# A change to a kernel

A Trainium2 kernel in raw Bass. Each change is traced through the code before it is run; then its result is given, and at the end why.

## The inputs

From the reference program:

~~~python
D_MODEL = 1024
BATCH = 1
SEQ = 256
DEPTH = 2
CHUNK = 64
D_A = D_MODEL // 2
S5_H = 16
S5_G = D_A // S5_H
S5_P = 64
DT_MIN = 1e-3
DT_MAX = 1e-1
D_B = D_MODEL - D_A
POOL_WINDOWS = (2, 4, 8, 16)
POOL_GROUPS = len(POOL_WINDOWS)
POOL_C = D_B // POOL_GROUPS
SB_HEADS = 16
SB_HEAD_DIM = D_MODEL // SB_HEADS
SB_BLOCK = 128
N_EXPERTS = 16
N_EXPERT_GROUPS = 4
EXPERTS_PER_GROUP = N_EXPERTS // N_EXPERT_GROUPS
TOP_K = 2
D_EXPERT = 512
PLE_DIM = 256
DEEPNORM_ALPHA = (2 * DEPTH) ** 0.25
DEEPNORM_BETA = (8 * DEPTH) ** -0.25
LN_EPS = 1e-5
N_EVEN = (DEPTH + 1) // 2
N_ODD = DEPTH // 2
F32 = jnp.float32
DEPTH_2 = 4
N_MIXERS = 3
N_CONV_LAYERS = (DEPTH_2 + 2) // 3
N_LRU_LAYERS = (DEPTH_2 + 1) // 3
N_MLA_LAYERS = DEPTH_2 // 3
CONV_WIDTH = 3
LRU_WIDTH = 1280
LRU_BLOCKS = 10
LRU_BLOCK_W = LRU_WIDTH // LRU_BLOCKS
LRU_CONV_WIDTH = 4
LRU_C = 8.0
MLA_HEADS = 8
Q_LORA_RANK = 384
KV_LORA_RANK = 256
QK_NOPE_DIM = 128
QK_ROPE_DIM = 64
V_HEAD_DIM = 128
Q_BLOCK = 128
def setup_inputs(seed=0):
    out = dict(first_inputs(seed))
    for name, value in second_inputs(seed + 1).items():
        if name != "x":
            out[name + "_2"] = value
    return out
def setup_inputs(seed=0):
    import zlib
    import numpy as np
    out = dict(_drawn_inputs(seed))
    spreads = {}
    factors = {'s5_lambda_re': 8.0,
     's5_c_im': 2.755,
     'lru_conv_b_2': 8.0,
     'lru_gate_a_b_2': 8.0,
     'lru_gate_x_b_2': 8.0,
     'mla_q_norm_2': 8.0,
     'mla_kv_norm_2': 8.0,
     'mla_qn_norm_2': 8.0,
     'mla_qr_norm_2': 8.0,
     'mla_kn_norm_2': 8.0,
     'mla_kr_norm_2': 8.0}
    for name, (base, spread) in spreads.items():
        noise = np.random.default_rng([zlib.crc32(name.encode()), seed]).standard_normal(out[name].shape)
        drawn = base * np.exp(spread * noise) if base else spread * noise
        out[name] = jnp.asarray(drawn.astype(out[name].dtype))
    for name, factor in factors.items():
        out[name] = (out[name] * factor).astype(out[name].dtype)
    return out
~~~

## The kernel

This version passes the check below. Parts that the changes do not touch are left out, as marked.

~~~python
import math
import concourse.bass as bass
import numpy as np
from concourse import mybir
from contextlib import ExitStack
from itertools import groupby
F32 = mybir.dt.float32
F32R = mybir.dt.float32r
BF16 = mybir.dt.bfloat16
I32 = mybir.dt.int32
ACT = mybir.ActivationFunctionType
ALU = mybir.AluOpType
AX = mybir.AxisListType
D = 1024
T = 256
P = 128
KC = D // P
TT = T // P
HALF = D // 2
BLOCKS_PER_TILE = 8
SLAB = 4
SLABS_PER_TILE = BLOCKS_PER_TILE // SLAB
TILE = BLOCKS_PER_TILE * P
RING = 6
LEAD = 4
RAW_TILES = 15
N_EXPERTS = 16
GROUPS = 4
# ... lines 29 to 31 left out
EXPERT_TILES = 12
MOE_FIRST = 10
D_EXPERT = 512
D_FF = 2816
# ... lines 36 to 44 left out
STAGES = [("s5",), ("moe", 0), ("sb",), ("moe", 1), ("conv", 0), ("ffn", 0), ("lru",), ("ffn", 1),
# ... lines 46 to 64 left out
    starts, at = [], 0
# ... lines 66 to 97 left out
        self.new, self.count, self.last = {}, {}, None
    def __getitem__(self, name):
        return self.semaphores[name]
    def next(self, name, *index, tile=None):
        self.last = name
        self.count[name] = self.count.get(name, 0) + 1
        self.new[(name,) + index] = self.count[name]
        if tile is not None:
            self.new["tile", tile] = (name, self.count[name])
        return 1
    def at(self, name, *index):
        return self.known[(name,) + index] if self.known else 1
# ... lines 110 to 114 left out
def build(nc, dram, columns, stages, known):
    starts, n_tiles = stream_plan(stages)
    ctx = ExitStack()
    with ctx:
        def sb(name, shape, dtype=F32):
            return ctx.enter_context(nc.sbuf_tensor(name, shape, dtype))
        def sem(name):
            return ctx.enter_context(nc.semaphore(name))
# ... lines 123 to 125 left out
        w_hi = sb("w_hi", [P, RING, TILE], F32R)
        w_lo = sb("w_lo", [P, RING, TILE], F32R)
# ... lines 128 to 130 left out
        x_hi = sb("x_hi", [P, KC, T], F32R)
        x_lo = sb("x_lo", [P, KC, T], F32R)
# ... lines 133 to 160 left out
        psum = [ctx.enter_context(nc.psum_tensor(f"bank{i}", [P, 2 * T], F32)) for i in range(8)]
        Q, Y = psum[:4], psum[4:]
        raw_in = [sem(f"raw_in{i}") for i in range(RING)]
# ... lines 164 to 174 left out
        did = {who: Did({name: sem(f"{who}_{name.replace(' ', '_')}") for name in names},
                        known and known[who]) for who, names in SIGNALS.items()}
        pe_did, act_did, dve_did, pool_did = did["pe"], did["act"], did["dve"], did["pool"]
# ... lines 178 to 187 left out
        def column(name, i=0, n=1):
            at = columns[name] + i
            return par[:, at:at + n]
# ... lines 191 to 198 left out
        def tokens(tt):
            return slice(tt * P, (tt + 1) * P)
        def half_of(half):
            return slice(half * HALF, (half + 1) * HALF)
# ... lines 203 to 213 left out
        act_at, dve_at, pe_at = Stream(), Stream(), Stream()
        def splits(n):
            return n + 1 - RAW_TILES
        def weights_ready(pe, n):
            if n < RAW_TILES:
                pe.wait_ge(raw_in[n % RING], 16 * (n // RING + 1))
            else:
                pe.wait_ge(lo_done, splits(n))
        def split_hi(act, tiles=2):
            for n in range(act_at.tile, min(act_at.tile + tiles, n_tiles)):
                act.wait_ge(raw_in[n % RING], 16 * (n // RING + 1))
                if n >= RING:
                    used, count = pe_did.tile(n - RING)
                    act.wait_ge(used, count)
                nc.scalar.activation(w_hi[:, n % RING, :], raw[:, n % RING, :], ACT.Copy).then_inc(hi_done, 1)
                act_at.tile = n + 1
        def split_lo(dve, tiles=2):
            for n in range(dve_at.tile, min(dve_at.tile + tiles, n_tiles)):
                dve.wait_ge(hi_done, splits(n))
                nc.vector.tensor_tensor(w_lo[:, n % RING, :], raw[:, n % RING, :],
                                        w_hi[:, n % RING, :].bitcast(F32), ALU.subtract).then_inc(lo_done, 1)
                dve_at.tile = n + 1
        def lead_of(st):
            return (starts + [n_tiles])[st] + LEAD
# ... lines 238 to 242 left out
        def slab_of(t, b):
            s = slice(b * P, (b + SLAB) * P)
            return w_hi[:, t % RING, s], w_lo[:, t % RING, s]
        def three(out, hi, lo, xh, xl, start, stop, shared=False):
# ... lines 247 to 249 left out
        def three_by_token(out, xh, xl, slab, start, stop):
            hi, lo = slab
            nc.tensor.matmul(out, xh, hi, start=start, stop=False)
            nc.tensor.matmul(out, xh, lo, start=False, stop=False)
            return nc.tensor.matmul(out, xl, hi, start=False, stop=stop)
        def next_block(pe):
            t, b = divmod(pe_at.block, BLOCKS_PER_TILE)
            if b == 0:
                weights_ready(pe, t)
            pe_at.block += 1
            return t, b
        def signal_product(last, result, t, b):
            tile = t if b == BLOCKS_PER_TILE - 1 else None
            if result:
                last.then_inc(pe_did[result[0]], pe_did.next(*result, tile=tile))
            elif tile is not None:
                last.then_inc(pe_did["tile"], pe_did.next("tile", tile=tile))
        def product(pe, n_out, ks, xh, xl, out, fill, ready=None, claim=True):
            for n in range(n_out):
                for k in range(ks):
# ... lines 270 to 272 left out
                    hi, lo = block_of(t, b)
# ... lines 274 to 283 left out
        def before(pe, b):
            for who, label in drained.pop(number(b), []):
                pe.wait_ge(did[who][label[0]], did[who].at(*label))
        def after(b, *users):
            drained[number(b)] = list(users)
# ... lines 289 to 304 left out
        def newton_dve(dve, v, r, scratch, label=None):
# ... lines 306 to 308 left out
            if label is None:
                link(dve, "dve", last)
            else:
                last.then_inc(dve_did[label[0]], dve_did.next(*label))
                dve.wait_ge(dve_did[label[0]], dve_did.at(*label))
        square_sum, mean_square, rstd_tok, newton_tok = (norm[:, 2 * i:2 * i + 2] for i in range(4))
# ... lines 315 to 320 stand in the diff
            if kind(st + 1) == "raw":
# ... lines 322 to 335 stand in the diff
                for tt in range(TT):
                    if c % 4 == 0:
                        pe.wait_ge(dve_did["x"], dve_did.at("x", st, tt, c // 4))
# ... lines 339 to 344 stand in the diff
                nc.scalar.preload_act_table_set("natural_log_exp_and_others")
                for tt in range(TT):
                    if tt == 0:
                        split_hi(act, late[0])
                    act.wait_ge(dve_did["mean"], dve_did.at("mean", st, tt))
                    link(act, "act", nc.scalar.activation(hidden_buf[:, 4 * tt:4 * tt + 4, :].rearrange("p a t -> p (a t)"), x[:, tt, :], ACT.Square,
                                                          bias=minus_mean[:, tt:tt + 1], accum_out=row_square[:, tt:tt + 1]))
                    link(act, "act", nc.scalar.activation(ln_rstd[:, tt:tt + 1], row_square[:, tt:tt + 1], ACT.Ln,
# ... lines 353 to 361 stand in the diff
                    for q in range(2):
# ... lines 363 to 368 stand in the diff
                    act.wait_ge(pe_did["x turned"], pe_did.at("x turned", st, c))
                    nc.scalar.activation(x_hi[:, c, :], psum[c][:, 0:T], ACT.Copy, scale=column(name, at + c)).then_inc(
                        act_did["x_hi"], act_did.next("x_hi", st, c))
                square_x(act, st, 0)
                square_x(act, st, 1)
        def square_x(act, st, tt):
            for half in range(2):
                act.wait_ge(dve_did["x"], dve_did.at("x", st, tt, half))
# ... lines 377 to 382 stand in the diff
            if stages[st][0] in LN_STAGES:
                spare = Q if kind(st + 1) == "raw" else Y
                def add_z(tt, half):
                    dve.wait_ge(pe_did["y"], pe_did.at("y", st, tt, half))
                    part = x[:, tt, half_of(half)]
                    if st == 0 and tt + half == 0:
                        dve.wait_ge(x_in, 16)
                    nc.vector.scalar_tensor_tensor(part, part, 1.0 if stages[st][0] == "moe" else ALPHA, Y[2 * tt + half][:, :], ALU.mult, ALU.add,
                                                   accum_out=row_sum[:, tt, half:half + 1]).then_inc(dve_did["z"], dve_did.next("z", st, tt, half))
                def mean(tt):
                    for half in range(2):
                        dve.wait_ge(dve_did["z"], dve_did.at("z", st, tt, half))
                    nc.vector.tensor_scalar(minus_mean[:, tt:tt + 1], row_sum[:, tt, 0:1], row_sum[:, tt, 1:2], -1.0 / D, ALU.add, ALU.mult).then_inc(
                        dve_did["mean"], dve_did.next("mean", st, tt))
                def center(tt):
                    dve.wait_ge(dve_did["mean"], dve_did.at("mean", st, tt))
                    if tt == 0:
                        dve.wait_ge(ln_in, 16 * (1 + sum(s[0] in LN_STAGES for s in stages[:st])))
                    for half in range(2):
                        last = nc.vector.scalar_tensor_tensor(spare[2 * tt + half][:, :], x[:, tt, half_of(half)], minus_mean[:, tt:tt + 1],
                                                              ln_rows[:, 0, half_of(half)], ALU.add, ALU.mult)
                    last.then_inc(dve_did["scaled"], dve_did.next("scaled", st, tt))
                def finish(tt):
                    dve.wait_ge(act_did["seed"], act_did.at("seed", st, tt))
                    link(dve, "dve", nc.vector.tensor_scalar(ln_var[:, tt:tt + 1], row_square[:, tt:tt + 1], 1.0 / D, LN_EPS, ALU.mult, ALU.add))
                    newton_dve(dve, ln_var[:, tt:tt + 1], ln_rstd[:, tt:tt + 1], ln_tmp[:, tt:tt + 1])
                    dve.wait_ge(dve_did["scaled"], dve_did.at("scaled", st, tt))
                    for half in range(2):
                        nc.vector.scalar_tensor_tensor(x[:, tt, half_of(half)], spare[2 * tt + half][:, :], ln_rstd[:, tt:tt + 1],
                                                       ln_rows[:, 1, half_of(half)], ALU.mult, ALU.add).then_inc(
                            dve_did["x"], dve_did.next("x", st, tt, half))
                if stages[st][0] == "moe":
# ... lines 415 to 418 left out
                    add_z(1, 1)
                    mean(1)
# ... lines 421 to 426 stand in the diff
                    add_z(0, 1)
                    mean(0)
                    center(0)
                    split_lo(dve, late[0])
# ... lines 431 to 436 left out
            else:
                for tt in range(TT):
                    for half in range(2):
                        dve.wait_ge(pe_did["y"], pe_did.at("y", st, tt, half))
                        part = x[:, tt, half_of(half)]
                        nc.vector.tensor_tensor(part, part, Y[2 * tt + half][:, :], ALU.add).then_inc(
                            dve_did["x"], dve_did.next("x", st, tt, half))
            nxt = kind(st + 1)
# ... lines 445 to 455 stand in the diff
                dve.wait_ge(act_did["x_hi"], act_did.at("x_hi", st, c))
                name, at = gain(st + 1)
                nc.vector.scalar_tensor_tensor(x_lo[:, c, :], psum[c][:, 0:T], column(name, at + c),
                                               x_hi[:, c, :].bitcast(F32), ALU.mult, ALU.subtract).then_inc(
                    dve_did["x_lo"], dve_did.next("x_lo", st, c))
            split_lo(dve, late[1])
        def four(b):
            return b[:, :].rearrange("p (c t) -> p c t", t=P)
        def chunks_of(ap, tt, q):
            return ap[:, 4 * q:4 * q + 4, tokens(tt)]
        def input_ready(pe, st, tiles=range(TT)):
            def ready(k):
                if st and kind(st) == "raw":
                    if k % 4 == 0:
                        for tt in tiles:
                            pe.wait_ge(dve_did["x_lo"], dve_did.at("x_lo", st - 1, tt, k // 4))
                elif st:
                    pe.wait_ge(dve_did["x_lo"], dve_did.at("x_lo", st - 1, k))
                elif k % 2 == 0:
                    pe.wait_ge(dve_did["x_lo"], dve_did.at("x_lo", st - 1, k // 2))
            return ready
# ... lines 477 to 480 left out
        def rms_dve(dve, st):
            dve.wait_ge(act_did["x squared"], act_did.at("x squared", st - 1, TT - 1))
            nc.vector.tensor_scalar(mean_square, square_sum, 1.0 / D, NORM_EPS, ALU.mult, ALU.add).then_inc(
# ... lines 484 to 490 left out
                last = nc.tensor.matmul(b[:, tokens(tt)], rstd_tok[:, tt:tt + 1].to_broadcast([P, P]), column("ident", 0, P),
                                        start=True, stop=True)
            last.then_inc(pe_did["rstd spread"], pe_did.next("rstd spread", st))
            after(b, ("dve", ("rstd copy", st)))
        def spread_dve(dve, st, b):
            dve.wait_ge(pe_did["rstd spread"], pe_did.at("rstd spread", st))
            nc.vector.tensor_copy(rstd[:, :], b[:, 0:T]).then_inc(dve_did["rstd copy"], dve_did.next("rstd copy", st))
            dve.wait_ge(dve_did["rstd copy"], dve_did.at("rstd copy", st))
# ... lines 499 to 533 left out
                            mm = nc.tensor.transpose(bank(H3[j])[:, c % 2, tokens(tt)], hidden[:, tt, c * P:(c + 1) * P], column("ident", 0, P))
# ... lines 535 to 628 left out
        def ffn_dve(dve, st):
# ... lines 630 to 642 left out
            def rest_of_h(u):
                for j in range(widths[u] // (2 * P)):
                    dve.wait_ge(act_did["h_hi"], act_did.at("h_hi", st, u, j))
                    nc.vector.tensor_tensor(pair(h_lo, j), bank(H3[j]), pair(h_hi, j).bitcast(F32), ALU.subtract).then_inc(
# ... lines 647 to 676 left out
        def ple_pe(pe, st, half):
            li = stages[st][1]
            assert pe_at.block == (starts[st] + half) * BLOCKS_PER_TILE
            for n in (starts[st] + half,):
                pe_at.block += BLOCKS_PER_TILE
                weights_ready(pe, n)
                pe.wait_ge(dve_did["start lo"], dve_did.at("start lo", "p"))
# ... lines 684 to 691 left out
        def moe_pe(pe, st):
            logits = Q[0][:, 0:2 * TT * N_EXPERTS].rearrange("p (t j e) -> p t j e", t=TT, j=2)
            before(pe, Q[0])
            pe.wait_ge(dve_did["start lo"], dve_did.at("start lo", "router"))
# ... lines 696 to 723 left out
        def moe_act(act, st):
            def tanh_of_gate(half):
                for tt in range(TT):
                    act.wait_ge(pe_did["ple gate"], pe_did.at("ple gate", st, half, tt))
                    nc.scalar.activation(ple_tanh[:, tt, half_of(half)], Q[2 * (1 - half) + tt][:, :], ACT.Tanh, scale=0.5).then_inc(
# ... lines 729 to 734 left out
            for tt in range(TT):
                nc.scalar.activation(x_rows_hi[:, tt, :], x[:, tt, :], ACT.Copy).then_inc(act_did["x_hi"], act_did.next("x_hi", st, "rows", tt))
# ... lines 737 to 746 left out
            for i in range(4):
                act.wait_ge(pe_did["gathered"], pe_did.at("gathered", st, i))
                nc.scalar.activation(pair(x_hi, i), bank(Q[i]), ACT.Copy).then_inc(act_did["xg_hi"], act_did.next("xg_hi", st, i))
# ... lines 750 to 765 left out
        def gather_pe(pe, st):
# ... lines 767 to 780 left out
                        last = nc.tensor.transpose(bank(Q[(2, 3, 1)[i]])[:, j % 2, tokens(tt)], slots[:, tt, j * P:(j + 1) * P], column("ident", 0, P))
                last.then_inc(pe_did["gathered"], pe_did.next("gathered", st, "turned", i))
                after(Q[(2, 3, 1)[i]], ("act", ("xg_hi", st, "turned", i)))
            for i in range(4):
                before(pe, Q[i])
                for c in (2 * i, 2 * i + 1):
                    for tt in range(TT):
                        if i == 0:
                            pe.wait_ge(dve_did["x_lo"], dve_did.at("x_lo", st, "rows", tt))
# ... lines 790 to 807 left out
        def router_dve(dve):
            dve.wait_ge(act_did["start hi"], act_did.at("start hi", "router"))
            nc.vector.tensor_tensor(rw[:, :, 1, :], column("router_w", 0, KC * N_EXPERTS).rearrange("p (k e) -> p k e", e=N_EXPERTS),
                                    rw[:, :, 0, :].bitcast(F32), ALU.subtract).then_inc(dve_did["start lo"], dve_did.next("start lo", "router"))
# ... lines 812 to 868 left out
            v(nc.vector.tensor_tensor(table, column("places", 0, 32).rearrange("p (a b) -> p a b", b=GROUPS),
                                      big.unsqueeze(1).to_broadcast([P, 2 * GROUPS, GROUPS]), ALU.mult))
# ... lines 871 to 899 left out
        def experts_pe(pe, st):
# ... lines 901 to 906 left out
            def up(u, part, banks, label):
                pos, e, visits = UNITS[u]
                for first in (4 * part, 4 * part + 2):
                    n = take_tile()
                    for tt in range(visits):
                        if first == 0:
                            before(pe, banks[tt])
                        for j in range(SLABS_PER_TILE):
# ... lines 915 to 919 left out
                            xh, xl = input_of(pos, tt, k)
# ... lines 921 to 934 left out
                        mm = nc.tensor.transpose(at, hidden[:, tt, c * P:(c + 1) * P], column("ident", 0, P))
# ... lines 936 to 939 left out
            def down(u, half):
                pos, e, visits = UNITS[u]
                for first in (0, 2):
                    n = take_tile()
                    if first == 0 or visits == TT:
                        pe.wait_ge(dve_did["h_lo"], dve_did.at("h_lo", st, u, first // 2))
# ... lines 946 to 959 left out
            def scatter(pos, half):
                parts = range(TT if pos == 0 else 1)
# ... lines 962 to 1053 left out
        def experts_dve(dve, st):
# ... lines 1055 to 1064 left out
            def rest_of_h(u):
                visits = UNITS[u][2]
                for j in range(visits):
                    dve.wait_ge(act_did["h_hi"], act_did.at("h_hi", st, u, j))
                    nc.vector.tensor_tensor(h_part(h_lo, u, j), turned(H3[j], visits), h_part(h_hi, u, j).bitcast(F32), ALU.subtract).then_inc(
                        dve_did["h_lo"], dve_did.next("h_lo", st, u, j))
            def rest_of_y(pos, half):
                for tt in range(TT if pos == 0 else 1):
                    dve.wait_ge(act_did["y_hi"], act_did.at("y_hi", st, pos, tt, half))
                    at = y_slot(pos, tt, half)
                    nc.vector.tensor_tensor(y_lo[:, at, :], y_bank(pos, tt, half)[:, :], y_hi[:, at, :].bitcast(F32), ALU.subtract).then_inc(
# ... lines 1076 to 1101 left out
        def outer_pe(pe, st, ks, k_first, k_last, held=0, behind_first=None):
            slabs = []
# ... lines 1104 to 1109 left out
            by_token = tiles[-held:] if held else []
# ... lines 1111 to 1205 left out
        def rest_of_c(dve, st, i, src):
            dve.wait_ge(act_did["c_hi"], act_did.at("c_hi", st, i))
            nc.vector.tensor_tensor(pair(c_lo, i), src, pair(c_hi, i).bitcast(F32), ALU.subtract).then_inc(
# ... lines 1209 to 1236 left out
        def conv_dve(dve, st):
# ... lines 1238 to 1271 left out
            for _ in range(3):
# ... lines 1273 to 1277 left out
        sb_v = region(4096, 2, D)
        sb_log = region(6144, 2, 2, WIDE)
        sb_soft = region(7680, 2, 2, WIDE)
# ... lines 1281 to 1309 stand in the diff
                heads = (2 * c, 2 * c + 1)
                for h_ in heads:
                    before(pe, sb_bank(h_))
                if c == 0:
                    pe.wait_ge(act_did["q"], act_did.at("q", st, 3))
                    pe.wait_ge(dve_did["k"], dve_did.at("k", st, 7))
                for cols, keys, queries in ((FIRST, slice(0, P), slice(0, T)), (LATER, slice(P, T), slice(P, T))):
                    for h_ in heads:
                        r = sb_rows(h_)
                        last = nc.tensor.matmul(sb_bank(h_)[:, cols], sb_k[r, c, keys], sb_q[r, c, queries], start=cols is FIRST, stop=True,
                                                skip_group_check=True)
                last.then_inc(pe_did["scores"], pe_did.next("scores", st, c))
# ... lines 1322 to 1330 left out
            def values(c):
                b = psum[c // 2 % 2]
                if c % 2 == 0:
                    before(pe, b)
                pe.wait_ge(dve_did["weights"], dve_did.at("weights", st, c))
                if c == 0:
                    pe.wait_ge(dve_did["v copy"], dve_did.at("v copy", st, 3))
                for cols, tile, queries in ((FIRST, 0, slice(0, T)), (LATER, 1, slice(P, T))):
                    for h_ in (2 * c, 2 * c + 1):
                        last = nc.tensor.matmul(bank(b)[sb_rows(h_), c % 2, queries], sb_v[:, tile, h_ * SB_DIM:(h_ + 1) * SB_DIM],
                                                sb_w[:, c % 2, h_ % 2, cols], start=tile == 0, stop=tile == 1, skip_group_check=True)
# ... lines 1342 to 1351 stand in the diff
                if c < SB_PAIRS:
                    scores(c)
                log_weights(c - 2)
                values(c - 3)
            outer_pe(pe, st, range(KC), 0, KC - 1, 4, lambda: values(SB_PAIRS - 1))
        def sb_act(act, st):
            def logs(c):
                first = sb_log[:, c % 2, 0, :]
                both = sb_log[:, c % 2, :, :].rearrange("p j a -> p (j a)")
                act.wait_ge(pe_did["scores"], pe_did.at("scores", st, c))
                if c > 1:
                    act.wait_ge(dve_did["softplus"], dve_did.at("softplus", st, c - 2))
                link(act, "act", nc.scalar.activation(first, sb_bank(2 * c)[:, 0:WIDE], ACT.Abs))
# ... lines 1365 to 1376 stand in the diff
                logs(c)
                split_hi(act)
            for c in range(2, SB_PAIRS + 2):
# ... lines 1380 to 1393 left out
        def sb_dve(dve, st):
            strict = column("strict", 0, T).unsqueeze(1).to_broadcast([P, 2, T])
            def magnitude(c):
                dve.wait_ge(pe_did["scores"], pe_did.at("scores", st, c))
                nc.vector.tensor_scalar(sb_log[:, c % 2, 1, :].bitcast(mybir.dt.int32), sb_bank(2 * c + 1)[:, 0:WIDE].bitcast(mybir.dt.int32), 0x7FFFFFFF, None, ALU.bitwise_and).then_inc(
                    dve_did["magnitude"], dve_did.next("magnitude", st, c))
            def softplus(c):
# ... lines 1401 to 1403 left out
                for h_ in (2 * c, 2 * c + 1):
                    last = nc.vector.scalar_tensor_tensor(sb_soft[:, c % 2, h_ % 2, :], sb_bank(h_)[:, 0:WIDE], 0.0, sb_log[:, c % 2, h_ % 2, :],
                                                          ALU.max, ALU.add)
# ... lines 1407 to 1433 stand in the diff
                if 2 < c < SB_PAIRS + 1:
                    softplus(c - 1)
                diagonal = sb_w[:, c % 2, :, DIAGONAL]
# ... lines 1437 to 1459 left out
        def lru_pe(pe, st):
# ... lines 1461 to 1467 left out
            def inner(g):
                pe.wait_ge(dve_did["inner lo"], dve_did.at("inner lo", st, g))
                for j, name in enumerate(("r", "i")):
                    b = lru_inner_bank(g, j)
                    before(pe, b)
                    for n in range(2):
                        t, place = next_block(pe)
                        hi, lo = block_of(t, place)
# ... lines 1476 to 1497 left out
        def lru_act(act, st):
            def first_tap(g):
# ... lines 1500 to 1503 left out
                last.then_inc(act_did["inner hi"], act_did.next("inner hi", st, "first tap", g))
# ... lines 1505 to 1598 left out
        def lru_dve(dve, st):
# ... lines 1600 to 1605 left out
            def taps(g):
                dve.wait_ge(dve_did["rec"], dve_did.at("rec", st, g))
                dve.wait_ge(act_did["inner hi"], act_did.at("inner hi", st, "first tap", g))
# ... lines 1609 to 1615 left out
            def inner_lo(g):
                dve.wait_ge(act_did["inner hi"], act_did.at("inner hi", st, g))
                nc.vector.tensor_tensor(pair(c_lo, g), pair(lru_x, g), pair(c_hi, g).bitcast(F32), ALU.subtract).then_inc(
# ... lines 1619 to 1743 left out
        GROUPS_OF_HEADS = {"k0": (3, 2), "k1": (3, 2), "r": (0, 3), "n0": (0, 3), "n1": (0, 3), "v0": (3, 2), "v1": (3, 2)}
# ... lines 1745 to 1751 left out
        def head_stat(ap, g, tt):
            at, n = HEAD_STATS["k" if g[0] == "k" else g]
            n //= 2
            first = at + tt * n + (4 if g == "k1" else 0)
# ... lines 1756 to 1759 left out
        def mla_pe(pe, st):
# ... lines 1761 to 1764 left out
            for part, first, count in (("a", 0, 2), ("a", 2, 2), ("b", 0, 4), ("a", 4, 2), ("a", 6, 2), ("b", 4, 4)):
# ... lines 1766 to 1769 left out
                for tt in range(TT):
                    out = (Q[tt] if part == "a" else Q[2 + tt])[:, 0:width]
                    for j in range(count):
                        k, cols = first + j, slice(j * width, (j + 1) * width)
# ... lines 1774 to 1793 left out
                        last = nc.tensor.transpose(bank(Y[i])[:, n, tokens(tt)], latent[:, tt, c * P:(c + 1) * P], column("ident", 0, P))
                last.then_inc(pe_did["latent turned"], pe_did.next("latent turned", st, i))
                after(Y[i], ("dve", ("latent lo", st, i)))
            def heads(g):
                first, ks = GROUPS_OF_HEADS[g]
# ... lines 1799 to 1826 left out
                            last = nc.tensor.transpose(bank(psum[b])[:, c % 2, tokens(tt)], rows[:, tt, c * P:(c + 1) * P], column("ident", 0, P))
# ... lines 1828 to 1839 left out
                last = nc.tensor.transpose(psum[2][:, tokens(tt)], kr_turned[:, tt, :], column("ident", 0, P))
# ... lines 1841 to 1843 left out
            def scores(n):
                b = Q[n % 2]
                before(pe, b)
                if n == 0:
                    pe.wait_ge(act_did["turned copy"], act_did.at("turned copy", st, "kr"))
                    pe.wait_ge(dve_did["turned copy"], dve_did.at("turned copy", st, "k", 3))
                if n in (4, 6):
                    pe.wait_ge(act_did["turned copy"], act_did.at("turned copy", st, "q", n // 2))
                rows = slice(ROPE * (n % 2), ROPE * (n % 2) + ROPE)
                for out, qs, ks_ in ((b[:, 0:P], slice(0, P), slice(0, P)), (b[:, P:WIDE], slice(P, T), slice(0, T))):
                    nc.tensor.matmul(out, m_q[:, n, qs], m_k[:, n, ks_], start=qs.start == 0, stop=True, skip_group_check=True)
                    last = nc.tensor.matmul(out, m_qr[rows, n // 2, qs], m_kr[rows, ks_], start=False, stop=True, skip_group_check=True)
                last.then_inc(pe_did["scores"], pe_did.next("scores", st, n))
                after(b, ("dve", ("minus max", st, n)))
# ... lines 1858 to 1863 left out
                    last = nc.tensor.transpose(b[:, s_], m_p[:, n % 3, s_], column("ident", 0, P))
# ... lines 1865 to 1973 left out
        def mla_dve(dve, st):
# ... lines 1975 to 2033 left out
            def factors(name, tiles=0):
                at, n = HEAD_STATS[name]
                dve.wait_ge(act_did["head squared"], act_did.at("head squared", st, "k1" if name == "k" else name))
                by_token = lambda ap: ap[:, at:at + n].rearrange("p (t h) -> p t h", t=TT)
# ... lines 2038 to 2097 left out
        CHUNKS = T // 2
# ... lines 2099 to 2137 left out
        def s5_pe(pe, st):
# ... lines 2139 to 2178 left out
                        last = nc.tensor.transpose(Q[part][:, P * c:P * c + P], s5_b_once[part][:, 4 * c:4 * c + 4, :], column("ident", 0, P))
# ... lines 2180 to 2210 left out
            def read_out(c):
# ... lines 2212 to 2218 left out
                first = 8 * (c // 2) + c % 2
                for q in range(4):
                    for even in range(2):
                        c_ = (s5_c_once if even else s5_c)[q // 2]
                        cols = slice(1, CHUNKS) if even else slice(CHUNKS, T)
# ... lines 2224 to 2380 left out
        tt, stt, ts = nc.vector.tensor_tensor, nc.vector.scalar_tensor_tensor, nc.vector.tensor_scalar
# ... lines 2382 to 2435 left out
        def s5_dve(dve, st):
# ... lines 2437 to 2501 left out
            def gated_lo(c, n):
                dve.wait_ge(act_did["c_hi"], act_did.at("c_hi", st, S5_C_PARTS[c]))
                stt(c_lo[:, c:c + n, :], s5_out[:, c:c + n, :], 0.5, c_hi[:, c:c + n, :].bitcast(F32), ALU.mult, ALU.subtract).then_inc(
# ... lines 2505 to 2530 left out
            dve.wait_ge(act_did["start hi"], act_did.at("start hi", "p"))
            nc.vector.scalar_tensor_tensor(p_lo[:, :, :], ple_raw, 0.5, p_hi[:, :, :].bitcast(F32), ALU.mult, ALU.subtract).then_inc(
# ... lines 2533 to 2543 left out
        def s5_pool(pool, st):
            pool.wait_ge(pe_did["uv"], pe_did.at("uv", st, S5_FILLS[-1]))
            pool.dma_start(x[:, :, :], dram["x"]).then_inc(x_in, 16)
            pool.wait_ge(dve_did["start lo"], dve_did.at("start lo", "p"))
            pool.wait_ge(pe_did["read out"], pe_did.at("read out", st, 3))
        block = ctx.enter_context(nc.Block())
        @block.sync
        def _(sp):
            expert_at = {}
            for st, s in enumerate(stages):
                if s[0] == "moe":
                    n = starts[st] + MOE_FIRST
                    for u in range(N_EXPERTS + 1):
                        parts = [(u, part) for part in range(8)] if u < N_EXPERTS else []
# ... lines 2558 to 2562 left out
            for n in range(n_tiles):
# ... lines 2564 to 2569 left out
                if n == RING:
                    late = columns["mix_norm"]
                    sp.dma_start(par[:, late:], dram["par"][:, late:]).then_inc(late_in, 16)
# ... lines 2573 to 2575 left out
                if n >= RING:
# ... lines 2577 to 2579 left out
                    else:
                        sp.wait_ge(lo_done, splits(n - RING))
# ... lines 2582 to 2584 left out
                else:
                    if at == (0, 0):
                        sp.wait_ge(dve_did["order"], dve_did.at("order", st))
                        first = [sp.value_load(order[0:1, pos:pos + 1]) for pos in range(GROUPS)]
                    u, part = at
                    source = dram["stream"][bass.DynSlice(first[u // 4] + (starts[st] + MOE_FIRST + EXPERT_TILES * (u % 4) + part), 1)].rearrange("a p n -> (a p) n")
                sp.dma_start(raw[:, n % RING, :], source).then_inc(raw_in[n % RING], 16)
            for tt in range(TT):
                for half in range(2):
                    sp.wait_ge(dve_did["x"], dve_did.at("x", len(stages) - 1, tt, half))
                    sp.dma_start(dram["out"][:, tt, half_of(half)], x[:, tt, half_of(half)]).then_inc(out_done, 16)
            sp.wait_ge(out_done, 64)
        @block.gpsimd
        def _(pool):
            nc.gpsimd.memset(ones[:, :], 1.0).then_inc(pool_did["ones"], pool_did.next("ones"))
            rows = 0
            for st, s in enumerate(stages):
                if s[0] == "s5":
                    s5_pool(pool, st)
                if s[0] in LN_STAGES:
                    if rows:
                        pool.wait_ge(dve_did["x"], dve_did.at("x", st - 1, TT - 1, 1))
                    pool.dma_start(ln_rows[:, :, :].rearrange("p a d -> p (a d)"), dram["ln"][rows:rows + 1, :].to_broadcast([P, 2 * D])).then_inc(ln_in, 16)
                    rows += 1
        @block.scalar
        def _(act):
# ... lines 2611 to 2634 left out
        def _(dve):
# ... lines 2636 to 2657 left out
        def _(pe):
# ... lines 2659 to 2678 left out
def blocks(w):
    k, n = w.shape
    return w.reshape(k // P, P, n // P, P).transpose(2, 0, 1, 3).reshape(-1, P, P)
def chunks(v):
    return np.ascontiguousarray(v.reshape(-1, P).T)
def slabs(w):
    k, n = w.shape
    return w.reshape(k // P, P, n // P, P).transpose(0, 2, 1, 3).reshape(-1, P, P)
def ffn_slabs(w1, w3, w2, widths):
    out, at = [], 0
    downs = []
    for u, width in enumerate(widths):
        cols = slice(at, at + width)
# ... lines 2692 to 2705 left out
    columns, at = {}, 0
# ... lines 2707 to 2711 left out
def kernel(**inputs):
# ... lines 2713 to 2727 left out
    places = np.concatenate([(in_place + (in_place > 0)) * P, group_at * EXPERT_TILES * (N_EXPERTS // GROUPS)])
    put("places", np.tile(places.reshape(1, -1).astype(np.float32), (P, 1)))
# ... lines 2730 to 2772 left out
    for stage in STAGES:
        kind = stage[0]
        if kind == "ffn":
            w = a["ffn_w_gu_2"][stage[1]]
            parts = ffn_slabs(w[:, :D_FF], w[:, D_FF:], a["ffn_w_down_2"][stage[1]], unit_widths())
        elif kind == "moe":
            proj, gate = a["ple_w_proj"][stage[1]], a["ple_w_gate"][stage[1]]
            parts = [slabs(proj[:, :HALF]), slabs(proj[:, HALF:]), slabs(gate[:, :HALF]), slabs(gate[:, HALF:])]
            for e in range(N_EXPERTS):
                w1, w3, w2 = (a[n][stage[1]][e] for n in ("moe_w1", "moe_w3", "moe_w2"))
                parts += [slabs(w1), slabs(w3), slabs(w2[:, :HALF]), slabs(w2[:, HALF:])]
        elif kind == "s5":
            w = a["ab_w_out"][0]
            w_in = blocks(a["ab_w_in"][0]).reshape(4, 16, P, P)
            w_v = slabs(a["ab_w_in"][0][:, 512:]).reshape(4, 8, P, P)
            glu = blocks(a["s5_w_glu"][0]).reshape(4, 4, P, P)
            parts = [w_in[0], w_v[0], w_v[1], w_in[1], w_v[2], w_v[3]] + [blocks(w_) for w_ in a["pool_w"][0]] + [np.zeros((4, P, P), np.float32)]
            parts += [slabs(w[512:]), glu[:, :2].reshape(-1, P, P), glu[:, 2:].reshape(-1, P, P), slabs(w[:512])]
# ... lines 2791 to 2797 stand in the diff
        elif kind == "lru":
            w = blocks(a["lru_w_in_2"][0])
            inner = np.stack([a["lru_gate_a_w_2"][0].reshape(5, 2, P, P), a["lru_gate_x_w_2"][0].reshape(5, 2, P, P)], 1)
            inner = inner.reshape(5, 4, P, P)
            parts = [w[80:128], inner[0], w[128:144], inner[1], w[144:160], inner[2], w[0:16], inner[3], w[16:32], inner[4], w[32:80],
                     slabs(a["lru_w_out_2"][0])]
        elif kind == "mla":
            w = a["mla_w_down_2"][0]
            q_rope, kv_ = np.concatenate([w[:, :384], w[:, 640:], w[:, 640:]], 1), w[:, 384:640]
            parts = []
            for at in (0, HALF):
                parts += [slabs(q_rope[at:at + HALF]), slabs(kv_[at:at + HALF])]
# ... lines 2810 to 2812 left out
            parts += [slabs(np.ascontiguousarray(g).reshape(len(g), -1)) for g in groups]
            parts += [slabs(a["mla_w_o_2"][0])]
# ... lines 2815 to 2817 left out
    _, n_tiles = stream_plan(STAGES)
# ... lines 2819 to 2841 left out
    _, known = program(None)
# ... lines 2843 to 2846 left out
~~~

## The check

Each version is built for the chip and then run in the instruction-level simulator with its race detector on. The run must end, and the outputs must be finite and agree with the reference within bounds. A version can fail by a data race, a semaphore race, a deadlock, NaN or inf, wrong values, a read of memory that it has not written, or a refusal by the build. The simulator fills memory that was never written with NaN and refuses most reads of bytes that still belong to an earlier tile. The race detector takes semaphore waits and drains, with what follows from them, as order. Queue order serves between TensorE's matmuls and transposes, except in the row-tile case below; on another engine it does not order a compute instruction's write after an earlier compute instruction's read, whatever the distance. It also counts as data races, when nothing orders them, two engines on one PSUM bank and 32-partition quadrant, reads included; two matmuls from different row tiles of one tiling mode into one bank and quadrant; and two Pool instructions in which different Q7 cores both read or both write the same 16 partitions, the cores being counted from each operand's start partition. A wait on an engine's compute instruction covers its earlier compute instructions. Most reads of SBUF or PSUM bytes last written under another tensor's name are refused, padding included.

## Change 1, to the kernel above

~~~diff
--- before.py
+++ after.py
@@ -315,6 +315,15 @@
         row_sum = norm[:, 8:12].rearrange("p (t h) -> p t h", t=TT)
         minus_mean, row_square = (norm[:, 12 + 2 * i:14 + 2 * i] for i in range(2))
         ln_var, ln_rstd, ln_tmp = (norm[:, 36 + 2 * i:38 + 2 * i] for i in range(3))
+        def turn_x(pe, st, tt):
+            for q in range(2):
+                b = Q[2 * tt + q]
+                before(pe, b)
+                pe.wait_ge(dve_did["x"], dve_did.at("x", st, tt, q))
+                for c in range(4):
+                    last = nc.tensor.transpose(b[:, c * P:(c + 1) * P], x[:, tt, (4 * q + c) * P:(4 * q + c + 1) * P], column("ident", 0, P))
+                last.then_inc(pe_did["x turned"], pe_did.next("x turned", st, tt, q))
+                after(b, ("dve", ("x_lo", st, tt, q)))
         def close_pe(pe, st):
             if kind(st + 1) == "end":
                 return
@@ -322,14 +331,8 @@
                 for tt in range(TT):
                     if stages[st + 1][0] == "moe":
                         ple_pe(pe, st + 1, tt)
-                    for q in range(2):
-                        b = Q[2 * tt + q]
-                        before(pe, b)
-                        pe.wait_ge(dve_did["x"], dve_did.at("x", st, tt, q))
-                        for c in range(4):
-                            last = nc.tensor.transpose(b[:, c * P:(c + 1) * P], x[:, tt, (4 * q + c) * P:(4 * q + c + 1) * P], column("ident", 0, P))
-                        last.then_inc(pe_did["x turned"], pe_did.next("x turned", st, tt, q))
-                        after(b, ("dve", ("x_lo", st, tt, q)))
+                    if stages[st + 1][0] == "moe" or tt == 0:
+                        turn_x(pe, st, tt)
                 return
             for c in range(KC):
                 before(pe, psum[c])
@@ -339,6 +342,8 @@
                     last = nc.tensor.transpose(psum[c][:, tokens(tt)], x[:, tt, c * P:(c + 1) * P], column("ident", 0, P))
                 last.then_inc(pe_did["x turned"], pe_did.next("x turned", st, c))
                 after(psum[c], ("dve", ("x_lo", st, c)))
+        def by_token(st):
+            return st < len(stages) and stages[st][0] == "sb"
         def close_act(act, st):
             if stages[st][0] in LN_STAGES:
                 late = LATE_TILES[stages[st][0]]
@@ -353,9 +358,8 @@
                                                           bias=column("ln_eps"), scale=1.0 / D))
                     nc.scalar.activation(ln_rstd[:, tt:tt + 1], ln_rstd[:, tt:tt + 1], ACT.Exp, scale=-0.5).then_inc(
                         act_did["seed"], act_did.next("seed", st, tt))
-                    if tt == (1 if stages[st][0] == "moe" else 0):
+                    if tt == (1 if stages[st][0] == "moe" else 0) and not by_token(st + 1):
                         split_hi(act, late[1])
-            assert act_at.tile == min(lead_of(st + 1), n_tiles), (st, act_at.tile)
             nxt = kind(st + 1)
             if nxt == "raw":
                 for tt in range(TT):
@@ -363,6 +367,9 @@
                         act.wait_ge(pe_did["x turned"], pe_did.at("x turned", st, tt, q))
                         nc.scalar.activation(chunks_of(x_hi, tt, q), four(Q[2 * tt + q]), ACT.Copy).then_inc(
                             act_did["x_hi"], act_did.next("x_hi", st, tt, q))
+                    if tt == 0 and by_token(st + 1):
+                        split_hi(act, late[1])
+            assert act_at.tile == min(lead_of(st + 1), n_tiles), (st, act_at.tile)
             if nxt == "rms":
                 name, at = gain(st + 1)
                 for c in range(KC):
@@ -377,6 +384,11 @@
             nc.scalar.activation(hidden_buf[:, 4 * tt:4 * tt + 4, :].rearrange("p a t -> p (a t)"), x[:, tt, :], ACT.Square,
                                  accum_out=square_sum[:, tt:tt + 1]).then_inc(
                 act_did["x squared"], act_did.next("x squared", st, tt))
+        def rest_of_x(dve, st, tt):
+            for q in range(2):
+                dve.wait_ge(act_did["x_hi"], act_did.at("x_hi", st, tt, q))
+                nc.vector.tensor_tensor(chunks_of(x_lo, tt, q), four(Q[2 * tt + q]), chunks_of(x_hi, tt, q).bitcast(F32), ALU.subtract).then_inc(
+                    dve_did["x_lo"], dve_did.next("x_lo", st, tt, q))
         def close_dve(dve, st):
             late = LATE_TILES.get(stages[st][0], (0, 0))
             assert dve_at.tile + sum(late) == min(lead_of(st + 1), n_tiles), (st, dve_at.tile)
@@ -421,6 +433,8 @@
                     center(0)
                     finish(0)
                     center(1)
+                    if by_token(st + 1):
+                        rest_of_x(dve, st, 0)
                     finish(1)
                 else:
                     add_z(0, 0)
@@ -445,11 +459,12 @@
             if nxt == "end":
                 return
             if nxt == "raw":
+                if by_token(st + 1):
+                    split_lo(dve, late[1])
+                    rest_of_x(dve, st, 1)
+                    return
                 for tt in range(TT):
-                    for q in range(2):
-                        dve.wait_ge(act_did["x_hi"], act_did.at("x_hi", st, tt, q))
-                        nc.vector.tensor_tensor(chunks_of(x_lo, tt, q), four(Q[2 * tt + q]), chunks_of(x_hi, tt, q).bitcast(F32), ALU.subtract).then_inc(
-                            dve_did["x_lo"], dve_did.next("x_lo", st, tt, q))
+                    rest_of_x(dve, st, tt)
                 split_lo(dve, late[1])
                 return
             for c in range(KC):
@@ -1281,29 +1296,55 @@
         sb_w = region(9216, 2, 2, WIDE)
         LATER, FIRST = slice(0, P), slice(P, WIDE)
         DIAGONAL, ACROSS = slice(0, T), slice(T, WIDE)
-        def token_product(pe, st, half, ks, xh, xl, name):
-            for tt in range(2):
-                before(pe, psum[2 * half + tt])
-            for k in range(ks):
-                places = [next_block(pe) for _ in range(4)]
-                t, b = places[0]
-                cols = slice(b * P, (b + 4) * P)
-                for tt in range(2):
-                    out = psum[2 * half + tt][:, :]
-                    xs_ = slice(tt * P, (tt + 1) * P)
-                    nc.tensor.matmul(out, xh[:, k, xs_], w_hi[:, t % RING, cols], start=(k == 0), stop=False)
-                    nc.tensor.matmul(out, xh[:, k, xs_], w_lo[:, t % RING, cols], start=False, stop=False)
-                    last = nc.tensor.matmul(out, xl[:, k, xs_], w_hi[:, t % RING, cols], start=False, stop=(k == ks - 1))
-                    signal_product(last, (name, st, 2 * half + tt) if k == ks - 1 else None, t, places[-1][1] if tt else 0)
-            for tt in range(2):
-                after(psum[2 * half + tt], ("dve", (name + " copy", st, 2 * half + tt)))
+        def v_slab(n, b, tt, k):
+            hi, lo = slab_of(n, b)
+            return three_by_token(psum[tt][:, :], x_hi[:, k, tokens(tt)], x_lo[:, k, tokens(tt)], (hi, lo), k == 0, k == KC - 1)
+        def v_by_token(pe, st):
+            first = pe_at.block // BLOCKS_PER_TILE
+            pe_at.block += SLAB * KC
+            for tt in range(TT):
+                before(pe, psum[tt])
+                for k in range(KC):
+                    n, b = first + k // 2, SLAB * (k % 2)
+                    if k % 4 == 0:
+                        pe.wait_ge(dve_did["x_lo"], dve_did.at("x_lo", st - 1, tt, k // 4))
+                    if tt == 0 and k == 4:
+                        turn_x(pe, st - 1, 1)
+                    if tt == 0 and b == 0:
+                        weights_ready(pe, n)
+                    last = v_slab(n, b, tt, k)
+                    if k == KC - 1:
+                        last.then_inc(pe_did["v"], pe_did.next("v", st, tt, tile=n if tt else None))
+                    elif tt and b:
+                        last.then_inc(pe_did["tile"], pe_did.next("tile", tile=n))
+                after(psum[tt], ("dve", ("v copy", st, tt)))
+        def v_by_slab(pe, st, behind_first):
+            for tt in range(TT):
+                before(pe, psum[tt])
+            for k in range(KC):
+                n, b = divmod(pe_at.block, BLOCKS_PER_TILE)
+                pe_at.block += SLAB
+                if b == 0:
+                    weights_ready(pe, n)
+                for tt in range(TT):
+                    last = v_slab(n, b, tt, k)
+                    tile = n if tt and b else None
+                    if k == KC - 1:
+                        last.then_inc(pe_did["v"], pe_did.next("v", st, 2 + tt, tile=tile))
+                    elif tile is not None:
+                        last.then_inc(pe_did["tile"], pe_did.next("tile", tile=tile))
+                if k == 1:
+                    behind_first()
+            for tt in range(TT):
+                after(psum[tt], ("dve", ("v copy", st, 2 + tt)))
         def sb_rows(h_):
             return slice(SB_DIM * (h_ % 2), SB_DIM * (h_ % 2) + SB_DIM)
         def sb_bank(h_):
             return psum[2 + 2 * ((h_ // 2 + 1) % 3) + h_ % 2]
         def sb_pe(pe, st):
+            v_by_token(pe, st)
             product(pe, 2 * KC, KC, x_hi, x_lo, lambda n: (psum[n // 2], bank(psum[n // 2])[:, n % 2, :]),
-                    lambda n: ("qk", st, n // 2) if n % 2 else None, input_ready(pe, st))
+                    lambda n: ("qk", st, n // 2) if n % 2 else None)
             for f in range(8):
                 after(psum[f], ("act", ("q", st, f)) if f < 4 else ("dve", ("k", st, f)))
             def scores(c):
@@ -1342,10 +1383,10 @@
                 last.then_inc(pe_did["values"], pe_did.next("values", st, c))
                 if c % 2:
                     after(b, ("dve", ("c_lo", st, c // 2)))
-            token_product(pe, st, 0, KC, x_hi, x_lo, "v")
-            scores(0)
-            scores(1)
-            token_product(pe, st, 1, KC, x_hi, x_lo, "v")
+            def first_scores():
+                scores(0)
+                scores(1)
+            v_by_slab(pe, st, first_scores)
             log_weights(0)
             scores(2)
             for c in range(3, SB_PAIRS + 2):
@@ -1365,12 +1406,14 @@
                 act.wait_ge(dve_did["magnitude"], dve_did.at("magnitude", st, c))
                 link(act, "act", nc.scalar.activation(both, both, ACT.Exp, scale=-1.0))
                 nc.scalar.activation(both, both, ACT.Ln, bias=1.0).then_inc(act_did["log"], act_did.next("log", st, c))
+            split_hi(act)
+            split_hi(act)
             for f in range(4):
                 split_hi(act)
                 act.wait_ge(pe_did["qk"], pe_did.at("qk", st, f))
                 nc.scalar.activation(pair(sb_q, f), bank(psum[f]), ACT.Copy, scale=SB_DIM ** -0.5).then_inc(
                     act_did["q"], act_did.next("q", st, f))
-            for _ in range(7):
+            for _ in range(5):
                 split_hi(act)
             nc.scalar.preload_act_table_set("natural_log_exp_and_others")
             for c in range(2):
@@ -1407,27 +1450,28 @@
                 link(dve, "dve", last)
                 diagonal = sb_soft[:, c % 2, :, DIAGONAL]
                 nc.vector.tensor_tensor(diagonal, diagonal, strict, ALU.mult).then_inc(dve_did["softplus"], dve_did.next("softplus", st, c))
+            def copy_v(half, tt):
+                dve.wait_ge(pe_did["v"], pe_did.at("v", st, 2 * half + tt))
+                nc.vector.tensor_copy(sb_v[:, tt, half_of(half)], psum[tt][:, :]).then_inc(
+                    dve_did["v copy"], dve_did.next("v copy", st, 2 * half + tt))
+            split_lo(dve)
+            copy_v(0, 0)
+            split_lo(dve)
+            copy_v(0, 1)
             for _ in range(4):
                 split_lo(dve)
             for f in range(4, 8):
                 split_lo(dve)
                 dve.wait_ge(pe_did["qk"], pe_did.at("qk", st, f))
                 nc.vector.tensor_copy(pair(sb_k, f - 4), bank(psum[f])).then_inc(dve_did["k"], dve_did.next("k", st, f))
-            def copy_v(half):
-                for tt in range(2):
-                    dve.wait_ge(pe_did["v"], pe_did.at("v", st, 2 * half + tt))
-                    nc.vector.tensor_copy(sb_v[:, tt, half * 512:(half + 1) * 512], psum[2 * half + tt][:, :]).then_inc(
-                        dve_did["v copy"], dve_did.next("v copy", st, 2 * half + tt))
-            split_lo(dve)
-            split_lo(dve)
-            copy_v(0)
             split_lo(dve)
             magnitude(0)
             magnitude(1)
             for c in range(2):
                 softplus(c)
                 split_lo(dve)
-            copy_v(1)
+            for tt in range(TT):
+                copy_v(1, tt)
             for c in range(2, SB_PAIRS + 2):
                 if c < SB_PAIRS:
                     magnitude(c)
@@ -2791,7 +2835,7 @@
         elif kind == "sb":
             w = a["sb_w_qkv"][0]
             v = w[:, 2 * D:].reshape(KC, P, 2, 4, P).transpose(2, 0, 3, 1, 4).reshape(-1, P, P)
-            parts = [blocks(w[:, :2 * D]), v, slabs(a["sb_w_out"][0])]
+            parts = [v[:len(v) // 2], blocks(w[:, :2 * D]), v[len(v) // 2:], slabs(a["sb_w_out"][0])]
         elif kind == "conv":
             w = a["conv_w_in_2"][stage[1]].reshape(D, 3, 4, 2 * P)
             parts = [blocks(w[:, j, i]) for i in range(4) for j in (1, 2, 0)] + [slabs(a["conv_w_out_2"][stage[1]])]
~~~

### Trace

1. Diff, in order.
- Hunk 1: `turn_x` is factored out. It transposes x[:, tt] into Q[2tt+q], increments "x turned" and registers x_lo as the drain.
- Hunk 2: `close_pe` calls it for both tt when moe is next, otherwise only for tt 0.
- Hunk 3: adds helper `by_token(st)`, true for "sb".
- Hunks 4-5: before sb, ACT's `split_hi(act, late[1])` moves behind x_hi of tt 0, and the assert moves down.
- Hunk 6: adds `rest_of_x` (x_lo).
- Hunks 7-8: before sb, DVE does x_lo(0) between center(1) and finish(1), then split_lo, then x_lo(1).
- Hunk 9: the first v half runs before q,k (psum 0,1) and the second half after, also in psum 0,1; `product` loses `ready`.
- Hunk 10: scores(0), scores(1) go behind k==1 of the second half.
- Hunks 11-12: the split_hi and split_lo calls and copy_v are rearranged.
- Hunk 13: the stream order becomes v half, qk, v half, out.

2. Does the stream match? v after the transpose is (half, k, j, p, c), so the first half is 32 blocks with k*4+j inside. `n, b = first + k // 2, SLAB * (k % 2)` gives block 4k: k=0 is tile 0 block 0, k=3 is tile 1 block 4, k=7 is tile 3 block 4. `pe_at.block += SLAB * KC` adds 32. Then qk takes 128 blocks (tiles 4-19), the second half tiles 20-23, and out 64 blocks (24-31). The parts list has the same order, and half h lands in `half_of(h)` of sb_v. The data agree.

3. Can the close into sb (st=1, moe) stall? DVE runs center(0), finish(0), center(1), then waits x_hi(0,q). ACT reaches x_hi(0) after both seeds; seed(1) needs mean(1), which DVE issued before center(0). x_hi(0) needs "x turned"(0), and PE needs x(0,0) and x(0,1) from finish(0). None of these needs finish(1), so DVE proceeds. ACT's late[1] splits reach at most tile start+3, whose slot was last used by start-3, a moe tile already consumed. DVE's split_lo(late[1]) waits those hi splits, which come before ACT's wait for x turned(1). PE issues turn_x(1) only after tiles 0 and 1, and both are in reach by then. The chain is acyclic.

4. Banks in the close. `spare` is Q. center(1) writes Q[2],Q[3] while PE transposes Q[0],Q[1] and ACT reads them, so the banks are disjoint. turn_x(1) q=0 writes Q[2] after x(1,0), whose instruction was the reader of Q[2]; finish half 1 still reads Q[3], which q=1 touches only after x(1,1). DVE reads Q[0] for x_lo only after x_hi(0,0) completed, while ACT may be on Q[1]. No pair shares a bank without a wait.

5. v_by_token, tt=0: `before(pe, psum[0])` pops x_lo(0,0), which itself follows x_hi(0,0), so both readers of bank 0 are through. k=0 waits x_lo(0,0), and k=4 waits x_lo(0,1) and then runs turn_x into banks 2,3. Does a transpose inside bank 0's open group spoil it? The Trainium skill's PSUM page says a clear covers only the output's bank and quadrants, so bank 0's bits stay. tt=1: bank 1's drain is x_lo(0,1); k=0 and k=4 wait x_lo(1,0) and x_lo(1,1). ACT writes x_hi token columns 128-255 while PE reads 0-127, which is disjoint.

6. Is a weight slot released early? Tile signals occur only for tt=1 with b=4, or at k==7 as "v" with `tile=n if tt else None`. Both token passes are behind them, since matmuls complete in order. weights_ready runs for each tile at tt=0 and PE keeps that knowledge for tt=1.

7. Ring liveness, tiles relative to start.
- ACT: 4,5; 6,7 (needs tiles 0,1 used, at tt=1 k=1 and k=3); then f=0..3: 8,9 up to 14,15, with waits qk0..qk3, whose last is tiles 10,11; then five calls, 16..25; then 26..29 after logs(0), logs(1).
- DVE: 4,5; copy_v(0,0); 6,7; copy_v(0,1); 8..15; f=4..7: 16..23; then 24,25; then 26..29.

qk on bank 0 waits v copy 0, and bank 1 waits v copy 1; DVE reaches the latter after lo 6,7, which need only tt=1 progress. qk7 uses tiles 18,19, with lo already issued at f=5. At f=7, tiles 22,23 need 16,17 used, which PE has. Tiles 24,25 need 18,19. Up to tile 29 both engines make 13 calls, as before (4+7+2 and 4+4+2+1+2), so the lead asserts keep holding.

8. Second half. PE enters with lo 20 coming from DVE f=6, and `before` on banks 0,1 waits q(0), q(1). After k==1, scores(0) needs q(3) and k(7). Neither depends on scores: k(7) needs qk7 and lo 22,23. Scores write banks 4,5 and 6,7, and the open groups are in 0,1. DVE then waits scores for magnitude and log for softplus. Its lo 26,27 need 20,21 used, and PE passes those with lo 21 ready. 28,29 need 22,23, also ready. copy_v(1) follows v(2), v(3). No cycle here.

9. Banks afterwards: scores(2) on banks 2,3 drains q(2), q(3). values(0) in bank 0 drains v copy 2, values(2) in bank 1 drains v copy 3, and values(0) also waits v copy 3 before reading sb_v. `log_weights` is left out; its banks cannot be read, though its place after the second v half is unchanged.

10. New early write: sb_v (region 4096) is now written before q,k. Who may still touch it from moe? v(0) completes after PE waited x(1,1), covering DVE through finish(1), which itself followed ACT's Square and seed(1). All moe matmuls precede v(0) on PE. What remains outstanding is x_hi(1), x_lo(1) and weight splits, in named buffers apart from the region. The write is ordered, with the region's base allocation unseen.

11. Dropping `input_ready` from the qk product: v_by_token has already waited all four x_lo, and x_hi follows from them. "x_lo" increments keep the order (0,0),(0,1),(1,0),(1,1), so counts agree. `by_token` is shadowed locally in outer_pe and in factors, each assigned before its use. The names "v", "v copy", "tile" and "x turned" existed. Operands keep the earlier types and engines.

12. Other closes: into moe, both turn_x calls, ACT splits and x_lo order are as before. The visible raw stages other than moe are only sb; `kind` itself is left out, but conv and ffn use the gain path.

13. Weighing: no fault was found. The riskiest new access is PE's first v product into psum[0] while the second token tile is still being normalised in Q[2],Q[3]; `before(pe, b)` with the drain ("dve", ("x_lo", st, tt, q)) and the bank split close it. The early sb_v copy is second, closed by the wait on "v". The forecast is a pass, with residual doubt about left-out lines.

Verdict before the run: it passes the check (chance of passing: 87 in 100).

### Result

The version passed the check. It also gave the right result on a Trainium2 chip.

## Why change 1 passed

A near version deadlocked:

~~~text
DeadlockException: Deadlock detected!
simulate(): machine quiescent with 11 timeline(s) still parked — deadlock:
  Core 0: ACT waits for PE, PE waits for DVE, DVE waits for ACT.
  Core 0: ACT is stuck at I-5066 (Activation, kernel.py:368): pe_x_turned (Sem120) is 6 and must be >= 7. PE I-14736 (Matmult, kernel.py:324) would add 1, but comes 4 instructions after I-14732, where PE is stuck; 69 more instructions would add to it.
[cut]
~~~

From that version to this one:

~~~diff
--- before.py
+++ after.py
@@ -460,5 +460,9 @@
                 return
             if nxt == "raw":
-                for tt in range(1 if by_token(st + 1) else 0, TT):
+                if by_token(st + 1):
+                    split_lo(dve, late[1])
+                    rest_of_x(dve, st, 1)
+                    return
+                for tt in range(TT):
                     rest_of_x(dve, st, tt)
                 split_lo(dve, late[1])
@@ -1305,8 +1309,8 @@
                     if k % 4 == 0:
                         pe.wait_ge(dve_did["x_lo"], dve_did.at("x_lo", st - 1, tt, k // 4))
+                    if tt == 0 and k == 4:
+                        turn_x(pe, st - 1, 1)
                     if tt == 0 and b == 0:
                         weights_ready(pe, n)
-                    if tt == 0 and k == 4:
-                        turn_x(pe, st - 1, 1)
                     last = v_slab(n, b, tt, k)
                     if k == KC - 1:
~~~

The easiest break is the loop between the second token tile's transposes and the weight splits. `turn_x(pe, st - 1, 1)` sits inside the first v product. ACT's x_hi of tile 1 waits for it, and DVE's `rest_of_x(dve, st, 1)` waits for that x_hi.

The passing version puts `split_lo(dve, late[1])` before `rest_of_x(dve, st, 1)`, and `turn_x` before `weights_ready(pe, n)` at k == 4. So the low parts of the late tiles do not depend on x_hi of tile 1, and the transposes do not wait for stream tile first + 2.

The near version had both orders reversed. Its message shows the cycle: ACT needs pe_x_turned 7 and has 6. That is four turns into the first moe plus two for token tile 0, so 7 is token tile 1, q = 0. PE is stuck at I-14732, ahead of I-14736, which would add it. The PE wait is not named; it is likely `pe.wait_ge(lo_done, splits(n))` for tile first + 2, whose split stood behind `rest_of_x` on DVE.

The deciding rule comes from the code's waits and the message: a wait holds back everything later on its queue. Either reordering alone looks enough, but that is not run.

The trace in hindsight. The forecast was right. Step 3 decided it: it notes that the late splits come before ACT's wait for the second turn, and that PE reaches `turn_x` after only stream tiles 0 and 1. Step 13 ranks a bank access as riskiest, while the near version's failure lay in the step 3 loop.

Recounted and holding: 13 split calls on each engine up to tile 29, qk on tiles 4 to 19, the second v half on 20 to 23, scores in banks 4 to 7 and then 2, 3.

Steps 9 and 10 rest on the left-out `log_weights` and region base, step 12 on the left-out `kind`, and step 3 on the unseen `LATE_TILES`. The pass settles these for this program in the simulator, and the chip run gave the right result.

To carry over. When one engine's transposes are moved inside a product that also waits for split weights, follow the split's own queue: check that neither the split nor the transpose stands behind a wait that needs the other.
